# A change to a kernel

A Trainium2 kernel in Tile. Each change is traced through the code before it is run; then its result is given, and at the end why.

## The inputs

From the reference program:

~~~python
D_MODEL = 2048
BATCH = 1
SEQ = 256
DEPTH = 2
RET_HEADS = 8
RET_QK_DIM = D_MODEL // 16
RET_V_DIM = 2 * RET_QK_DIM
RET_QK_WIDTH = RET_HEADS * RET_QK_DIM
RET_V_WIDTH = RET_HEADS * RET_V_DIM
RET_CHUNK = 128
RET_ROT_BASE = 10000.0
SWA_HEAD_DIM = 64
SWA_Q_HEADS = D_MODEL // SWA_HEAD_DIM
SWA_KV_HEADS = 8
SWA_Q_WIDTH = SWA_Q_HEADS * SWA_HEAD_DIM
SWA_KV_WIDTH = SWA_KV_HEADS * SWA_HEAD_DIM
SWA_WINDOW = 128
SWA_BLOCK = 128
IN_SPLITS = (RET_QK_WIDTH, RET_QK_WIDTH, RET_V_WIDTH, RET_V_WIDTH,
             SWA_Q_WIDTH, SWA_KV_WIDTH, SWA_KV_WIDTH, SWA_Q_WIDTH,
             D_MODEL, D_MODEL)
IN_WIDTH = sum(IN_SPLITS)
EPS = 1e-6
kernel_name = "hybrid_retention_swa_sink_adaln"
_drawn_inputs = setup_inputs
def setup_inputs(seed: int = 0) -> dict:
    key = jax.random.key(seed)
    ks = jax.random.split(key, 14)
    d = D_MODEL
    f32 = jnp.float32
    nrm = lambda k, shape: jax.random.normal(k, shape, f32)
    return {
        "x": nrm(ks[0], (BATCH, SEQ, d)),
        "c": nrm(ks[1], (BATCH, d)),
        "norm_w": 1.0 + 0.02 * nrm(ks[2], (DEPTH, d)),
        "ada_w": nrm(ks[3], (DEPTH, d, 3 * d)) * (0.5 * d ** -0.5),
        "ada_b": 0.01 * nrm(ks[4], (DEPTH, 3 * d)),
        "w_in": nrm(ks[5], (DEPTH, d, IN_WIDTH)) * (d ** -0.5),
        "ret_gn_w": 1.0 + 0.02 * nrm(ks[6], (DEPTH, RET_V_WIDTH)),
        "attn_sinks": nrm(ks[7], (DEPTH, SWA_Q_HEADS)),
        "w_ret_o": nrm(ks[8], (DEPTH, RET_V_WIDTH, d)) * (RET_V_WIDTH ** -0.5),
        "w_swa_o": nrm(ks[9], (DEPTH, SWA_Q_WIDTH, d)) * (SWA_Q_WIDTH ** -0.5),
        "w_out": nrm(ks[10], (DEPTH, d, d)) * (d ** -0.5),
        "final_norm_w": 1.0 + 0.02 * nrm(ks[11], (d,)),
    }
def setup_inputs(seed=0):
    import zlib
    import numpy as np
    out = dict(_drawn_inputs(seed))
    spreads = {}
    factors = {'norm_w': 8.0, 'ada_b': 7.167, 'ret_gn_w': 8.0, 'attn_sinks': 8.0, 'final_norm_w': 2.909}
    for name, (base, spread) in spreads.items():
        noise = np.random.default_rng([zlib.crc32(name.encode()), seed]).standard_normal(out[name].shape)
        drawn = base * np.exp(spread * noise) if base else spread * noise
        out[name] = __import__('jax').numpy.asarray(drawn.astype(out[name].dtype))
    for name, factor in factors.items():
        out[name] = (out[name] * factor).astype(out[name].dtype)
    return out
~~~

## The kernel

This version passes the check below.

~~~python
from collections import deque
from contextlib import ExitStack
import numpy as np
import concourse.bass as bass
import concourse.tile as tile
from concourse import mybir
from concourse._compat import with_exitstack
F32 = mybir.dt.float32
F32R = mybir.dt.float32r
AF = mybir.ActivationFunctionType
ALU = mybir.AluOpType
PSUM = bass.MemoryType.PSUM
DRAM = bass.MemoryType.DRAM
P = 128
D = 2048
S = 256
L = 2
KT = D // P
NC = 512
TK = 2
EPS = 1e-6
RH, RD, RV = 8, 128, 256
QH, KVH, HD = 32, 8, 64
NEG = -1e30
SLICES = ((3, 4, 4, 5), (8, 8))
LOOKAHEAD = 3
STEP_BUDGET = 1.4
PE_ONLY = 0.05
RET_CHUNKS = [(kind, g) for g in range(4) for kind in ("qk", "rg", "rv")]
REST = ([("mr", c) for c in range(4)] + [("ro", c) for c in range(4)] + [("sk", 0), ("sv", 0)]
        + [(kind, g) for g in range(4) for kind in ("sq", "sg")] + [("ms", c) for c in range(4)]
        + [("so", c) for c in range(4)] + [("wo", c) for c in range(4)])
SEQ = RET_CHUNKS + REST
IN_SEQ = [c for c in SEQ if c[0] not in ("ro", "so", "wo")]
FEATURE_MAJOR = ("qk", "sq", "sk", "sg")
def column_order():
    off = np.cumsum([0, 1024, 1024, 2048, 2048, 2048, 512, 512, 2048, 2048])
    starts = dict(zip(("rq", "rk", "rv", "rg", "sq", "sk", "sv", "sg", "mr", "ms"), (int(o) for o in off)))
    def halves(base, g):
        first = [np.arange(base + RD * h, base + RD * h + 64) for h in (2 * g, 2 * g + 1)]
        return first + [a + 64 for a in first]
    return [np.concatenate(halves(starts["rq"], c) + halves(starts["rk"], c)) if kind == "qk"
            else starts[kind] + NC * c + np.arange(NC) for kind, c in IN_SEQ]
def slice_bounds(l):
    edges = np.cumsum((0,) + SLICES[l])
    return [(int(a), int(b)) for a, b in zip(edges[:-1], edges[1:])]
def ada_blocks():
    blocks = []
    for l in range(L):
        for s, (k0, k1) in enumerate(slice_bounds(l)):
            feats = np.arange(k0 * P, k1 * P)
            blocks.append((("mod", l, s), l, np.concatenate([feats, D + feats])))
        blocks.append((("gate", l), l, 2 * D + np.arange(D)))
    return blocks
@with_exitstack
def trunk(ctx: ExitStack, tc: tile.TileContext, x, cT, normT, adabT, win, wro, wso, wout, gnT, sinks, fnw,
          cosT, sinT, decayT, swamask, identc, adaw, out):
    nc = tc.nc
    DVE, ACT, PE, POOL, SP = nc.vector, nc.scalar, nc.tensor, nc.gpsimd, nc.sync
    def pool(name, bufs=1, **kw):
        return ctx.enter_context(tc.tile_pool(name=name, bufs=bufs, **kw))
    const, upool, rapool, sigpool = pool("const"), pool("upool"), pool("rapool"), pool("sigpool", 4)
    wpool, small = pool("wpool", 4), pool("small", 2)
    dpool = pool("dpool", space=DRAM)
    pmm, pat = pool("pmm", 2, space=PSUM), pool("pat", space=PSUM)
    def load_const(shape, src, name):
        t = const.tile(shape, F32, name=name)
        ACT.dma_start(out=t, in_=src)
        return t
    free_banks, bank_of = deque(range(4)), {}
    def bank():
        while not free_banks:
            for gen in list(active):
                if turn(gen) is None:
                    active.remove(gen)
        b = free_banks.popleft()
        t = pat.tile([P, 512], F32, name=f"ps{b}")
        bank_of[id(t)] = (b, t)
        return t
    def release(*tiles):
        for t in tiles:
            free_banks.append(bank_of.pop(id(t))[0])
    def banks(n):
        yield from until(lambda: len(free_banks) >= n)
        return [bank() for _ in range(n)]
    def mm(o, lhsT, rhs, start, stop):
        PE.matmul(o, lhsT=lhsT, rhs=rhs, start=start, stop=stop, skip_group_check=True)
    def mm3(o, lh, ll, rh, rl, first, last):
        mm(o, lh, rh, first, False)
        mm(o, lh, rl, False, False)
        mm(o, ll, rh, False, last)
    def tt(o, a, b, op):
        DVE.tensor_tensor(out=o, in0=a, in1=b, op=op)
    def split(hi, lo, src):
        ACT.activation(hi, src, AF.Copy)
        tt(lo, src, hi.bitcast(F32), ALU.subtract)
    def tokens(ps):
        return ps.rearrange("p (t n) -> p t n", t=2)
    def feats(ps):
        return ps.rearrange("p (f s) -> p f s", f=4)
    def act_tiles(source, name):
        return [tuple(source.tile([P, 4, S], F32R, name=f"{name}{part}{c}", bufs=1) for part in "hl") for c in range(4)]
    urgent, waiting, active = deque(), deque(), []
    state = {"width": 2, "credit": 0.0, "ada": None, "ada_left": 0}
    def turn(gen):
        try:
            return next(gen)
        except StopIteration:
            return None
    def run_background(budget):
        state["credit"] = min(state["credit"], 0.0) + budget
        pace[1] += pace[0]
        while pace[1] >= 1.0 and pace[2] not in done:
            pace[1] -= 1.0
            state["credit"] -= ada_turn()
        for _ in range(2):
            if urgent:
                cost = turn(urgent[0])
                if cost is None:
                    urgent.popleft()
                else:
                    state["credit"] -= cost
        while waiting and len(active) < state["width"]:
            active.append(waiting.popleft())
        for gen in list(active):
            if state["credit"] <= 0:
                break
            cost = turn(gen)
            while cost == PE_ONLY:
                cost = turn(gen)
            active.remove(gen)
            if cost is not None:
                active.append(gen)
                state["credit"] -= cost
    def flush():
        while urgent:
            cost = turn(urgent[0])
            if cost is None:
                urgent.popleft()
            elif cost == 0.0:
                for gen in list(active):
                    if turn(gen) is None:
                        active.remove(gen)
                while waiting and len(active) < state["width"]:
                    active.append(waiting.popleft())
    def drain():
        flush()
        while active or waiting:
            while waiting and len(active) < state["width"]:
                active.append(waiting.popleft())
            for gen in list(active):
                if turn(gen) is None:
                    active.remove(gen)
    def until(cond):
        while not cond():
            yield 0.0
    def broadcast_columns(row, cols):
        ps = bank()
        for f in range(4):
            b = small.tile([P, P], F32, name="bcast")
            DVE.tensor_scalar(out=b, in0=ones, scalar1=cols[:, f:f + 1], scalar2=None, op0=ALU.mult)
            mm(ps[:, f * P:(f + 1) * P], b, ident, f == 0, True)
        ACT.activation(row, ps, AF.Copy)
        release(ps)
    c_pad = sigpool.tile([P, D // 2], F32, name="sig"), sigpool.tile([P, D // 2], F32, name="sig")
    for i, t in enumerate(c_pad):
        POOL.memset(t, 0.0)
        SP.dma_start(out=t[0:1, :], in_=cT[i:i + 1, :])
    ident = load_const([P, P], identc, "ident")
    norm_t = load_const([P, L, KT], normT, "norm_t")
    adab_t = load_const([P, L, 48], adabT, "adab_t")
    ones = const.tile([P, P], F32, name="ones")
    DVE.memset(ones, 1.0)
    mhalf = const.tile([P, 2], F32, name="mhalf")
    DVE.memset(mhalf, -0.5)
    c_row = const.tile([P, D], F32, name="c_row")
    for i in range(4):
        ps = bank()
        mm(ps, ones, c_pad[i // 2][:, (i % 2) * NC:(i % 2 + 1) * NC], True, True)
        ACT.activation(c_row[:, i * NC:(i + 1) * NC], ps, AF.Silu)
        release(ps)
    shift = const.tile([P, L, KT], F32, name="shift")
    scale = const.tile([P, L, KT], F32, name="scale")
    gate = const.tile([P, L, KT], F32, name="gate")
    def ada_block(key, l, src):
        nf = src.shape[0]
        part = small.tile([P, 32, 2], F32, name="ada_part")
        for f in range(nf):
            for h in range(2):
                raw = state.get("ada_pool", wpool).tile([P, TK * NC], F32, name="w_raw")
                SP.dma_start(out=raw, in_=src[f, :, h * 1024:(h + 1) * 1024])
                DVE.tensor_tensor_reduce(out=raw, in0=raw, in1=c_row[:, h * 1024:(h + 1) * 1024], scale=1.0, scalar=0.0,
                                         op0=ALU.mult, op1=ALU.add, accum_out=part[:, f, h:h + 1])
                yield 1.25
        tot = small.tile([P, 32], F32, name="ada_tot")
        tt(tot[:, 0:nf], part[:, 0:nf, 0], part[:, 0:nf, 1], ALU.add)
        if key[0] == "gate":
            tt(gate[:, l, :], tot[:, 0:nf], adab_t[:, l, 32:48], ALU.add)
        else:
            k0, k1 = slice_bounds(l)[key[2]]
            n = k1 - k0
            tt(shift[:, l, k0:k1], tot[:, 0:n], adab_t[:, l, k0:k1], ALU.add)
            tt(scale[:, l, k0:k1], tot[:, n:nf], adab_t[:, l, 16 + k0:16 + k1], ALU.add)
            DVE.scalar_tensor_tensor(out=scale[:, l, k0:k1], in0=scale[:, l, k0:k1], scalar=1.0,
                                     in1=norm_t[:, l, k0:k1], op0=ALU.add, op1=ALU.mult)
        yield 0.3
        done.add(key)
    done = set()
    ada_queue = deque()
    pace = [0.0, 0.0, None]
    def ada_turn():
        while ada_queue:
            cost = turn(ada_queue[0])
            if cost is not None:
                return cost
            ada_queue.popleft()
        return 0.0
    def ada_pace(key, steps_left):
        units = 2 * blocks[key].shape[0] + 1
        pace[:] = [units / steps_left, 0.0, key]
    def ada_finish(key):
        while key not in done and ada_turn():
            pass
    weights = {"ro": wro, "so": wso, "wo": wout}
    def source(l, kind, c):
        return weights[kind][l, c] if kind in weights else win[l, IN_SEQ.index((kind, c))]
    def slice_order(l, s):
        return RET_CHUNKS[::-1] if (len(SLICES[l]) - s) % 2 == 0 else RET_CHUNKS
    tasks = []
    for l in range(L):
        tasks += [(l, chunk, k0, k1) for s, (k0, k1) in enumerate(slice_bounds(l)) for chunk in slice_order(l, s)]
        tasks += [(l, chunk, 0, KT) for chunk in REST]
    steps = [(n, k, min(TK, k1 - k)) for n, (l, chunk, k0, k1) in enumerate(tasks) for k in range(k0, k1, TK)]
    progress = {"prep": 0, "step": 0, "task": 0}
    ready = {}
    def prep(upto):
        while progress["prep"] < min(upto, len(steps)):
            i = progress["prep"]
            n, k, nk = steps[i]
            raw = wpool.tile([P, TK * NC], F32, name="w_raw")[:, 0:nk * NC]
            SP.dma_start(out=raw.rearrange("p (k c) -> p k c", k=nk), in_=source(tasks[n][0], *tasks[n][1])[:, k:k + nk, :])
            if tasks[n][1] == ("wo", 3) and k < KT // 2:
                hi = rapool.tile([P, TK * NC], F32R, name=f"ral{k // TK}", bufs=1)
                lo = sigpool.tile([P, TK * NC], F32R, name="sig")
            else:
                hi = wpool.tile([P, TK * NC], F32R, name="w_hi")[:, 0:nk * NC]
                lo = wpool.tile([P, TK * NC], F32R, name="w_lo")[:, 0:nk * NC]
            split(hi, lo, raw)
            ready[i] = (hi, lo)
            progress["prep"] += 1
    def gemm(act, ps=None):
        n = progress["task"]
        l, (kind, c), k0, k1 = tasks[n]
        progress["task"] += 1
        fresh = ps is None
        if fresh:
            ps = pmm.tile([P, 1024], F32, name="ps_mm")
        while progress["step"] < len(steps) and steps[progress["step"]][0] == n:
            i = progress["step"]
            progress["step"] += 1
            ahead = LOOKAHEAD
            if (kind, c) == ("wo", 2):
                ahead += steps[i][1] // (2 * TK)
            prep(i + 1 + ahead)
            hi, lo = ready.pop(i)
            _, k, nk = steps[i]
            for j in range(nk):
                kk = k + j
                ah, al = (a[:, kk % 4, :] for a in act[kk // 4])
                first, last = fresh and kk == k0, kk == k1 - 1
                ks = slice(j * NC, (j + 1) * NC)
                passes = ((ah, hi), (al, hi), (ah, lo))
                if kind in FEATURE_MAJOR:
                    for f in range(4):
                        for m, (a, w) in enumerate(passes):
                            mm(ps[:, f * S:(f + 1) * S], w[:, j * NC + f * P:j * NC + (f + 1) * P], a,
                               first and m == 0 and f % 2 == 0, last and m == 2)
                else:
                    for t in range(2):
                        for m, (a, w) in enumerate(passes):
                            mm(ps[:, t * 512:(t + 1) * 512], a[:, t * P:(t + 1) * P], w[:, ks],
                               first and m == 0, last and m == 2)
            run_background(STEP_BUDGET * nk / TK)
        flush()
        return ps
    def gemm_halves(act, finish):
        n, base = progress["task"], progress["step"]
        progress["task"] += 1
        ps = pmm.tile([P, 1024], F32, name="ps_mm")
        count = KT // TK
        for t in range(2):
            for x in range(count):
                i = base + (x if t == 0 else (x + count // 2) % count)
                prep(min(i + 2 + LOOKAHEAD, base + count) if t == 0 else base + count + (x + 1 if x < count // 2 else 0))
                hi, lo = ready[i]
                for j in range(TK):
                    kk = steps[i][1] + j
                    ah, al = (a[:, kk % 4, t * P:(t + 1) * P] for a in act[kk // 4])
                    for m, (a, w) in enumerate(((ah, hi), (al, hi), (ah, lo))):
                        mm(ps[:, t * NC:(t + 1) * NC], a, w[:, j * NC:(j + 1) * NC],
                           x == 0 and j == 0 and m == 0, x == count - 1 and j == TK - 1 and m == 2)
                if t == 0:
                    run_background(STEP_BUDGET / 2)
            finish(t, ps)
        for i in range(base, base + count):
            ready.pop(i)
        progress["step"] = base + count
    def square_sums(h, sums, n, t):
        junk = bank()
        ACT.activation(junk, h[:, t, :], AF.Square, accum_out=sums[t][:, n:n + 1])
        release(junk)
    def sum_tiles():
        return [small.tile([P, 4], F32, name=f"sums{t}") for t in range(2)]
    def rstd_tokens(sums, t):
        v = small.tile([P, 1], F32, name=f"rs_v{t}")
        DVE.tensor_reduce(out=v, in_=sums[t], axis=mybir.AxisListType.X, op=ALU.add)
        DVE.tensor_scalar(out=v, in0=v, scalar1=1.0 / D, scalar2=EPS, op0=ALU.mult, op1=ALU.add)
        r = small.tile([P, 1], F32, name=f"rs_r{t}")
        POOL.tensor_tensor(out=r, in0=v, in1=mhalf[:, 0:1], op=ALU.pow)
        return r
    def transposed(h, i, ps=None):
        ps = bank() if ps is None else ps
        for j in range(2):
            for t in range(2):
                PE.transpose(ps[:, j * S + t * P:j * S + (t + 1) * P], h[:, t, (2 * i + j) * P:(2 * i + j + 1) * P], ident)
        return ps
    def modulate(l, u_parts, k, src):
        u = small.tile([P, 2, S], F32, name="u32")
        n = src.shape[-1] // S
        for j in range(n):
            ACT.activation(u[:, j, :], src[:, j * S:(j + 1) * S], AF.Identity, bias=shift[:, l, k + j:k + j + 1],
                           scale=scale[:, l, k + j:k + j + 1])
        hi, lo = u_parts[k // 4]
        split(hi[:, k % 4:k % 4 + n, :], lo[:, k % 4:k % 4 + n, :], u[:, 0:n, :])
    late = {}
    keep = {}
    def ret_inputs(pl, g):
        qk, rg, rv = (keep.pop((kind, g)) for kind in ("qk", "rg", "rv"))
        yield from until(lambda: done_heads[0] >= 2 * (g - 1) and (g == 0 or ("ret", g - 1) in keep))
        bc = [P, 2, S]
        made = []
        for src in range(2):
            a = feats(qk)[:, 2 * src:2 * src + 2, :]
            tc_ = pl.tile(bc, F32, name="rot_c", bufs=1)
            tt(tc_, a, late["cos"].unsqueeze(1).broadcast_to(bc), ALU.mult)
            ts_ = pl.tile(bc, F32, name="rot_s", bufs=1)
            tt(ts_, a, late["sin"].unsqueeze(1).broadcast_to(bc), ALU.mult)
            yield 1.2
            r32 = pl.tile(bc, F32, name="rot", bufs=2)
            for j in range(2):
                js = slice(64 * j, 64 * j + 64)
                tt(r32[0:64, j, :], tc_[js, 0, :], ts_[js, 1, :], ALU.subtract)
                tt(r32[64:128, j, :], tc_[js, 1, :], ts_[js, 0, :], ALU.add)
            yield 1.4
            hi = pl.tile(bc, F32R, name="rqh" if src == 0 else "rkh", bufs=2)
            lo = pl.tile(bc, F32R, name="rql" if src == 0 else "rkl", bufs=2)
            split(hi, lo, r32)
            made.append((hi, lo))
            yield 0.6
        yield from until(lambda: done_pv[0] >= 2 * g)
        vh = pl.tile([P, 2, NC], F32R, name="rvh", bufs=1)
        vl = pl.tile([P, 2, NC], F32R, name="rvl", bufs=1)
        split(vh, vl, tokens(rv))
        sg = pl.tile([P, 2, NC], F32, name="rgs", bufs=2)
        ACT.activation(sg, tokens(rg), AF.Silu)
        dec = pl.tile([P, 2, 384], F32, name="dec", bufs=1)
        SP.dma_start(out=dec, in_=decayT[g])
        yield 1.2
        keep["ret", g] = (made, (vh, vl), sg, dec)
    done_heads, done_pv = [0], [0]
    lanes = deque(range(2))
    def ret_head(pl, l, g, j, r_parts):
        yield from until(lambda: ("ret", g) in keep and lanes)
        lane = lanes.popleft()
        def tmp(shape, dtype, name):
            return pl.tile(shape, dtype, name=f"{name}{lane}", bufs=1)
        ((qh, ql), (kh, kl)), (vh, vl), sg, dec = keep["ret", g]
        (ps,) = yield from banks(1)
        for b in (1, 0):
            bs = slice(b * P, (b + 1) * P)
            mm3(ps[:, (1 - b) * S:(2 - b) * S], kh[:, j, bs], kl[:, j, bs], qh[:, j, :], ql[:, j, :], b == 1, True)
        yield PE_ONLY
        s32 = tmp([P, 384], F32, "s32")
        tt(s32, ps[:, P:512], dec[:, j, :], ALU.mult)
        release(ps)
        sh, sl = tmp([P, 384], F32R, "sh"), tmp([P, 384], F32R, "sl")
        split(sh, sl, s32)
        yield 1.0
        (pr,) = yield from banks(1)
        es = slice(j * RV, (j + 1) * RV)
        first = True
        for n, m, b in ((0, 0, slice(P, 2 * P)), (1, 0, slice(2 * P, 3 * P)), (1, 1, slice(0, P))):
            mm3(pr[:, n * RV:(n + 1) * RV], sh[:, b], sl[:, b], vh[:, m, es], vl[:, m, es], first, m == n)
            first = False
        done_pv[0] += 1
        yield PE_ONLY
        st, mv = tmp([P, 2, 6], F32, "bst"), tmp([P, 2, 2], F32, "bmv")
        for n in range(2):
            DVE.bn_stats(out=st[:, n, :], in_=pr[:, n * RV:(n + 1) * RV])
            DVE.bn_aggr(out=mv[:, n, :], in_=st[:, n, :])
        ve = tmp([P, 2], F32, "ve")
        DVE.tensor_scalar(out=ve, in0=mv[:, :, 1], scalar1=EPS, scalar2=None, op0=ALU.add)
        rs = tmp([P, 2], F32, "rs")
        POOL.tensor_tensor(out=rs, in0=ve, in1=mhalf, op=ALU.pow)
        yield 1.1
        nm = tmp([P, 2], F32, "nm")
        DVE.scalar_tensor_tensor(out=nm, in0=mv[:, :, 0], scalar=-1.0, in1=rs, op0=ALU.mult, op1=ALU.mult)
        rn = tmp([P, 2, RV], F32, "rn")
        for n in range(2):
            ACT.activation(rn[:, n, :], pr[:, n * RV:(n + 1) * RV], AF.Identity, bias=nm[:, n:n + 1], scale=rs[:, n:n + 1])
        release(pr)
        yield 0.1
        tt(rn, rn, sg[:, :, es], ALU.mult)
        yield 0.6
        (pt,) = yield from banks(1)
        transposed(rn, 0, pt)
        yield PE_ONLY
        hi, lo = r_parts[g]
        for e in range(2):
            gn = late["gn"][:, l, 4 * g + 2 * j + e:4 * g + 2 * j + e + 1]
            src = pt[:, e * S:(e + 1) * S]
            o = hi[:, 2 * j + e, :]
            ACT.activation(o, src, AF.Copy, scale=gn)
            DVE.scalar_tensor_tensor(out=lo[:, 2 * j + e, :], in0=src, scalar=gn, in1=o.bitcast(F32),
                                     op0=ALU.mult, op1=ALU.subtract)
        release(pt)
        lanes.append(lane)
        done_heads[0] += 1
        yield 1.0
    def k_parts(pl, ps):
        kh = pl.tile([P, KVH, S], F32R, name="skh", bufs=1)
        kl = pl.tile([P, KVH, S], F32R, name="skl", bufs=1)
        a = feats(ps)
        for par in range(2):
            for b in range(2):
                src = a[64 * par:64 * par + 64, 2 * b:2 * b + 2, :]
                hs = slice(4 * b + par, 4 * b + par + 3, 2)
                ACT.activation(kh[0:64, hs, :], src, AF.Copy)
                ACT.activation(kh[64:128, hs, :], src, AF.Copy)
                for o in (0, 64):
                    tt(kl[o:o + 64, hs, :], src, kh[0:64, hs, :].bitcast(F32), ALU.subtract)
                yield 1.3
        keep["sk"] = (kh, kl)
    def sv_parts(pl, ps):
        v = pl.tile([P, 2, KVH, 2, HD], F32R, name="svs", bufs=1)
        for t in range(2):
            src = tokens(ps)[:, t, :].rearrange("p (h d) -> p h d", h=KVH)
            ACT.activation(v[:, t, :, 0, :], src, AF.Copy)
            tt(v[:, t, :, 1, :], src, v[:, t, :, 0, :].bitcast(F32), ALU.subtract)
            yield 0.7
        keep["sv"] = v
    scored, attended = [0], [0]
    def q_parts(pl, g, ps):
        yield from until(lambda: scored[0] >= 2 * g)
        q = pl.tile([P, 8, S], F32R, name="sqs", bufs=1)
        a = feats(ps)
        for b in range(2):
            for par in range(2):
                src = a[64 * par:64 * par + 64, 2 * b:2 * b + 2, :]
                hs = slice(4 * b + par, 4 * b + par + 3, 2)
                ACT.activation(q[0:64, hs, :], src, AF.Copy, scale=HD ** -0.5)
                DVE.scalar_tensor_tensor(out=q[64:128, hs, :], in0=src, scalar=HD ** -0.5,
                                         in1=q[0:64, hs, :].bitcast(F32), op0=ALU.mult, op1=ALU.subtract)
                yield 0.65
        keep["sq", g] = q
    KEYS = (slice(0, P), slice(P, 3 * P))
    def swa_head(pl, l, g, kv, a_parts):
        yield from until(lambda: ("sq", g) in keep and "sk" in keep and "sv" in keep and lanes)
        lane = lanes.popleft()
        def tmp(shape, dtype, name):
            return pl.tile(shape, dtype, name=f"{name}{lane}", bufs=1)
        q, (kh, kl), v, mask = keep["sq", g], keep["sk"], keep["sv"], late["mask"]
        kvh = 2 * g + kv
        p, mx = tmp([P, 4, 384], F32, "sp"), tmp([P, 2, 4], F32, "smx")
        for blk in range(2):
            scores = yield from banks(2)
            for h2, sc in enumerate(scores):
                for i in range(2):
                    lq = q[:, 4 * kv + 2 * h2 + i, blk * P:(blk + 1) * P]
                    mm(sc[:, i * S:(i + 1) * S], lq, kh[:, kvh, :], i == 0, False)
                    mm(sc[:, i * S:(i + 1) * S], lq, kl[:, kvh, :], False, True)
            if blk == 1:
                scored[0] += 1
            yield PE_ONLY
            w = P * (blk + 1)
            for h in range(4):
                i = h % 2
                DVE.tensor_tensor_reduce(out=p[:, h, KEYS[blk]], in0=scores[h // 2][:, i * S:i * S + w], in1=mask[:, KEYS[blk]],
                                         scale=1.0, scalar=NEG, op0=ALU.add, op1=ALU.max, accum_out=mx[:, blk, h:h + 1])
            release(*scores)
            yield 1.6
        hh = slice(4 * kvh, 4 * kvh + 4)
        bc = [P, 2, 4]
        nm = tmp(bc, F32, "snm")
        DVE.scalar_tensor_tensor(out=nm, in0=mx, scalar=-1.0, in1=late["nsink"][:, l, hh].unsqueeze(1).broadcast_to(bc),
                                 op0=ALU.mult, op1=ALU.min)
        es = tmp(bc, F32, "ses")
        tt(es, nm, late["sink"][:, l, hh].unsqueeze(1).broadcast_to(bc), ALU.add)
        yield 0.2
        ACT.activation(es, es, AF.Exp)
        sm = tmp(bc, F32, "ssm")
        for blk in range(2):
            for h in range(4):
                ACT.activation(p[:, h, KEYS[blk]], p[:, h, KEYS[blk]], AF.Exp, bias=nm[:, blk, h:h + 1], scale=1.0,
                               accum_out=sm[:, blk, h:h + 1])
            yield 1.9
        rc = tmp(bc, F32, "src")
        tt(rc, sm, es, ALU.add)
        DVE.reciprocal(out=rc, in_=rc)
        for h in range(4):
            ACT.activation(p[:, h, KEYS[0]], p[:, h, KEYS[0]], AF.Copy, scale=rc[:, 0, h:h + 1])
        tt(p[:, :, KEYS[1]], p[:, :, KEYS[1]], rc[:, 1, :].unsqueeze(2).broadcast_to([P, 4, 2 * P]), ALU.mult)
        yield 1.5
        yield from until(lambda: attended[0] >= 2 * g)
        if kv == 0:
            keep["a32", g] = pl.tile([P, 4, S], F32, name="a32", bufs=1)
        yield from until(lambda: ("a32", g) in keep)
        a32 = keep["a32", g]
        for blk, keys in ((0, (0,)), (1, (1, 2))):
            po = None
            for n, c0 in enumerate(keys):
                (pt,) = yield from banks(1)
                for h in range(4):
                    PE.transpose(pt[:, h * P:(h + 1) * P], p[:, h, c0 * P:(c0 + 1) * P], ident)
                yield PE_ONLY
                ph, plo = tmp([P, 512], F32R, "ph"), tmp([P, 512], F32R, "pl")
                split(ph, plo, pt)
                release(pt)
                yield 0.7
                if po is None:
                    (po,) = yield from banks(1)
                lv = v[:, max(c0 - 1, 0), kvh, :, :]
                for m, part in enumerate((ph, plo)):
                    mm(po, lv, part, n == 0 and m == 0, n == len(keys) - 1 and m == 1)
                yield PE_ONLY
            low = pl.tile([64, 4, P], F32, name="atmp", bufs=1)
            pv = po.rearrange("p (h s) -> p h s", h=4)
            ACT.activation(low, pv[64:128], AF.Copy)
            for par in range(2):
                tt(a32[64 * par:64 * par + 64, 2 * kv:2 * kv + 2, blk * P:(blk + 1) * P],
                   pv[0:64, par::2, :], low[:, par::2, :], ALU.add)
            release(po)
            yield 0.8
        lanes.append(lane)
        done.add(("pv", l, g, kv))
        if all(("pv", l, g, i) in done for i in range(2)):
            yield from until(lambda: ("sg", g) in keep)
            tt(a32, a32, feats(keep.pop(("sg", g))), ALU.mult)
            split(*a_parts[g], a32)
            attended[0] += 2
            yield 2.4
    def gate_tile(kind, c, ps, func):
        t = sigpool.tile([P, 1024], F32, name="sig")
        ACT.activation(t, ps, func)
        keep[kind, c] = t
    def merge_first(c, ps):
        y = keep.pop(("mr", c))
        tt(y, ps, y, ALU.mult)
        state["credit"] -= 1.2
        SP.dma_start(out=y1d[c], in_=tokens(y))
    def merge_second(pl, c, ps, m_parts):
        yield from until(lambda: c == 0 or ("merged", c - 1) in keep)
        y1 = pl.tile([P, 1024], F32, name="stage", bufs=2)
        SP.dma_start(out=tokens(y1), in_=y1d[c])
        y = keep.pop(("ms", c))
        tt(y, ps, y, ALU.mult)
        tt(y, y, y1, ALU.add)
        yield 2.4
        for i in range(2):
            (pt,) = yield from banks(1)
            transposed(tokens(y), i, pt)
            yield PE_ONLY
            hi, lo = m_parts[c]
            split(hi[:, 2 * i:2 * i + 2, :], lo[:, 2 * i:2 * i + 2, :], pt.rearrange("p (f s) -> p f s", f=2))
            release(pt)
            yield 0.7
        keep["merged", c] = True
    hres = [dpool.tile([P, 2, NC], F32, name=f"hres{c}") for c in range(4)]
    y1d = [dpool.tile([P, 2, NC], F32, name=f"y1d{c}") for c in range(4)]
    blocks = dict(zip([b[0] for b in ada_blocks()], adaw))
    def ada_enqueue(key):
        ada_queue.append(ada_block(key, key[1], blocks[key]))
    for key in [b[0] for b in ada_blocks() if b[0][:2] == ("mod", 0)]:
        ada_enqueue(key)
    for key in [("gate", 0), ("mod", 1, 0), ("mod", 1, 1), ("gate", 1)]:
        ada_enqueue(key)
    def xpart(c):
        return x.rearrange("(t p) d -> p t d", p=P)[:, :, c * NC:(c + 1) * NC]
    def lift(s, n):
        k0, k1 = slice_bounds(0)[s]
        made = []
        for k in range(k0 + n, min(k0 + n + 2, k1)):
            ps = bank()
            for t in range(2):
                PE.transpose(ps[:, t * P:(t + 1) * P], xt[k // 4][:, t, (k % 4) * P:(k % 4 + 1) * P], ident)
            made.append((k, ps))
        return made
    with tc.tile_pool(name="start", bufs=1) as sp, tc.tile_pool(name="adaraw", bufs=8) as state["ada_pool"]:
        xt = [sp.tile([P, 2, NC], F32, name=f"x{c}") for c in range(4)]
        sums = sum_tiles()
        for _ in range(4):
            ada_turn()
        for c in range(4):
            SP.dma_start(out=xt[c], in_=xpart(c))
            for t in range(2):
                square_sums(xt[c], sums, c, t)
        r = [rstd_tokens(sums, t) for t in range(2)]
        def normalise(c):
            for t in range(2):
                ACT.activation(xt[c][:, t, :], xt[c][:, t, :], AF.Copy, scale=r[t])
        normalise(0)
        first = lift(0, 0) + lift(0, 2)
        for _ in range(4 * SLICES[0][0] - 6):
            ada_turn()
        prep(1)
        ada_finish(("mod", 0, 0))
        late["gn"] = load_const([P, L, KT], gnT, "gn_t")
        late["cos"] = load_const([P, S], cosT, "cos_t")
        late["sin"] = load_const([P, S], sinT, "sin_t")
        late["mask"] = load_const([P, 384], swamask, "mask_t")
        sk = const.tile([P, L, QH], F32, name="sink_t")
        SP.dma_start(out=sk, in_=sinks.rearrange("l h -> (l h)").partition_broadcast(P))
        late["sink"] = sk
        late["nsink"] = const.tile([P, L, QH], F32, name="nsink_t")
        DVE.tensor_scalar(out=late["nsink"], in0=sk, scalar1=-1.0, scalar2=None, op0=ALU.mult)
        u_parts = act_tiles(upool, "u")
        for k, ps in first:
            modulate(0, u_parts, k, ps[:, 0:S])
            release(ps)
        for c in range(1, 4):
            normalise(c)
        accs = {}
        def sliced(l, s, n):
            chunk = slice_order(l, s)[n]
            ps = gemm(u_parts, held_ps.pop(chunk, None))
            if s + 1 < len(SLICES[l]) and n >= len(RET_CHUNKS) - 2:
                held_ps[chunk] = ps
            elif chunk not in accs:
                kind, g = chunk
                src = sigpool if kind == "rv" else rapool
                nm = "sig" if kind == "rv" else f"ra{'h' if kind == 'qk' else 'l'}{g}"
                accs[chunk] = src.tile([P, 1024], F32, name=nm, **({} if kind == "rv" else {"bufs": 1}))
                ACT.activation(accs[chunk], ps, AF.Copy)
            else:
                tt(accs[chunk], ps, accs[chunk], ALU.add)
                state["credit"] -= 1.2
        held_ps = {}
        for s in range(len(SLICES[0]) - 1):
            ada_pace(("mod", 0, s + 1), 10 * -(-SLICES[0][s] // TK) - 1)
            for n in range(len(RET_CHUNKS)):
                sliced(0, s, n)
                if n == 9:
                    ada_finish(("mod", 0, s + 1))
                if n == 10:
                    for i in range(0, SLICES[0][s + 1], 2):
                        for k, ps in lift(s + 1, i):
                            modulate(0, u_parts, k, ps[:, 0:S])
                            release(ps)
    del state["ada_pool"]
    for l in range(L):
        done_heads[0] = done_pv[0] = scored[0] = attended[0] = 0
        keep.clear()
        with tc.tile_pool(name=f"ret{l}", bufs=1) as pl:
            if l > 0:
                accs = {}
                held = [pl.tile([P, 4, S], F32, name="rgs", bufs=2).rearrange("p f s -> p (f s)") for _ in range(2)]
                ada_finish(("mod", l, 0))
                u_parts = act_tiles(upool, "u")
                for i in range(8):
                    ps = transposed(h[i // 2], i % 2)
                    if i < 4:
                        modulate(l, u_parts, 2 * i, ps)
                    else:
                        ACT.activation(held[(i - 4) // 2][:, (i % 2) * 512:(i % 2 + 1) * 512], ps, AF.Copy)
                    release(ps)
                ada_pace(("mod", l, 1), 10 * SLICES[l][0] // TK - 1)
                for n in range(len(RET_CHUNKS)):
                    sliced(l, 0, n)
                    if n == 9:
                        ada_finish(("mod", l, 1))
                    if n == 10:
                        for i in range(4):
                            modulate(l, u_parts, 8 + 2 * i, held[i // 2][:, (i % 2) * 512:(i % 2 + 1) * 512])
            pace[0] = 0.0
            state["width"] = 3
            r_parts = [None] * 4
            def group_inputs(g):
                yield from ret_inputs(pl, g)
                r_parts[g] = tuple(rapool.tile([P, 4, S], F32R, name=f"ra{part}{g}", bufs=1) for part in "hl")
            for n, chunk in enumerate(RET_CHUNKS):
                sliced(l, len(SLICES[l]) - 1, n)
                keep[chunk] = accs[chunk]
                if chunk[0] == "rv":
                    g = chunk[1]
                    waiting.append(group_inputs(g))
                    for j in range(2):
                        waiting.append(ret_head(pl, l, g, j, r_parts))
            pace[:] = [0.2, 0.0, None]
            for c in range(4):
                ps = gemm(u_parts)
                gate_tile("mr", c, ps, AF.Sigmoid)
            drain()
            pace[0] = 0.45
            for c in range(4):
                ps = gemm(r_parts)
                merge_first(c, ps)
            drain()
        with tc.tile_pool(name=f"swa{l}", bufs=1) as pl:
            a_parts = act_tiles(rapool, "ra")
            urgent.append(k_parts(pl, gemm(u_parts)))
            urgent.append(sv_parts(pl, gemm(u_parts)))
            pace[0] = 0.25
            for g in range(4):
                ps = gemm(u_parts)
                urgent.append(q_parts(pl, g, ps))
                for kv in range(2):
                    waiting.append(swa_head(pl, l, g, kv, a_parts))
                ps = gemm(u_parts)
                gate_tile("sg", g, ps, AF.Silu)
            for c in range(4):
                ps = gemm(u_parts)
                gate_tile("ms", c, ps, AF.Sigmoid)
            drain()
        with tc.tile_pool(name=f"out{l}", bufs=1) as pl:
            m_parts = act_tiles(pl, "m")
            state["width"] = 3
            for c in range(4):
                ps = gemm(a_parts)
                waiting.append(merge_second(pl, c, ps, m_parts))
            drain()
            ada_finish(("gate", l))
            last = l == L - 1
            h = [rapool.tile([P, 2, NC], F32, name=f"rah{c}", bufs=1) for c in range(4)]
            sums = sum_tiles()
            if last:
                fn = pl.tile([P, D], F32, name="fn")
                SP.dma_start(out=fn, in_=fnw.partition_broadcast(P))
            for c in range(4):
                cs = slice(c * NC, (c + 1) * NC)
                bc = [P, 2, NC]
                res = pl.tile(bc, F32, name="stage", bufs=2)
                SP.dma_start(out=res, in_=xpart(c) if l == 0 else hres[c])
                gr = pl.tile([P, NC], F32, name="gr", bufs=2)
                broadcast_columns(gr, gate[:, l, 4 * c:4 * c + 4])
                def residual(t, ps, c=c, gr=gr, res=res):
                    o = h[c][:, t, :]
                    tt(o, ps[:, t * NC:(t + 1) * NC], gr, ALU.mult)
                    tt(o, o, res[:, t, :], ALU.add)
                    square_sums(h[c], sums, c, t)
                    if not last:
                        SP.dma_start(out=hres[c][:, t, :], in_=o)
                    if c < 3:
                        if last:
                            tt(o, o, fn[:, c * NC:(c + 1) * NC], ALU.mult)
                        return
                    r = rstd_tokens(sums, t)
                    for i in (0, 3, 1, 2) if last else range(4):
                        o = h[i][:, t, :]
                        if last and i == 3:
                            DVE.scalar_tensor_tensor(out=o, in0=o, scalar=r, in1=fn[:, i * NC:(i + 1) * NC],
                                                     op0=ALU.mult, op1=ALU.mult)
                        elif i % 2 == 0:
                            DVE.tensor_scalar(out=o, in0=o, scalar1=r, scalar2=None, op0=ALU.mult)
                        else:
                            ACT.activation(o, o, AF.Copy, scale=r)
                        if last:
                            SP.dma_start(out=out[t * P:(t + 1) * P, i * NC:(i + 1) * NC], in_=o)
                if c < 3:
                    ps = gemm(m_parts)
                    for t in range(2):
                        residual(t, ps)
                else:
                    gemm_halves(m_parts, residual)
def tables():
    half = RD // 2
    inv = (np.float32(1.0) / (np.float32(10000.0) ** np.linspace(0.0, 1.0, half, dtype=np.float32))).astype(np.float32)
    ang = (np.arange(S, dtype=np.float32)[None, :] * inv[:, None]).astype(np.float32)
    cos = np.cos(ang.astype(np.float64)).astype(np.float32)
    sin = np.sin(ang.astype(np.float64)).astype(np.float32)
    gamma = 1.0 - 2.0 ** (-5.0 - np.arange(RH, dtype=np.float64))
    i = np.arange(P)
    rel = i[None, :] - i[:, None]
    dec = np.zeros((4, P, 2, 384))
    for h in range(RH):
        diag = np.where(rel >= 0, gamma[h] ** np.maximum(rel, 0), 0.0)
        off = gamma[h] ** (P + rel)
        dec[h // 2, :, h % 2, :] = np.concatenate([diag, diag, off], axis=1)
    dec *= RD ** -0.5
    q, k = i[:, None], np.arange(2 * P)[None, :]
    first = np.where(q >= i[None, :], 0.0, NEG)
    dist = q + P - k
    second = np.where((dist >= 0) & (dist < P), 0.0, NEG)
    return dict(cosT=np.concatenate([cos, cos]), sinT=np.concatenate([sin, sin]), decayT=dec.astype(np.float32),
                swamask=np.concatenate([first, second], axis=1).astype(np.float32), identc=np.eye(P, dtype=np.float32))
def columns(a, *lead):
    a = np.asarray(a).reshape(*lead, -1, P)
    return np.moveaxis(a, -1, 0)
def chunked(w, cols):
    w = np.asarray(w)
    return np.stack([np.stack([rows(w[l][:, c]) for c in cols]) for l in range(L)])
def rows(w):
    return w.reshape(KT, P, -1).transpose(1, 0, 2)
ARGS = ["x", "cT", "normT", "adabT", "win", "wro", "wso", "wout", "gnT", "sinks", "fnw",
        "cosT", "sinT", "decayT", "swamask", "identc"]
def kernel(**inputs):
    import concourse.bacc as bacc
    from concourse.bass_utils import run_bass_kernel_spmd
    plain = [np.arange(NC * c, NC * (c + 1)) for c in range(4)]
    ada_w = np.asarray(inputs["ada_w"])
    ada = [ada_w[l][:, cols].T.reshape(-1, P, D) for _, l, cols in ada_blocks()]
    host = dict(
        x=np.asarray(inputs["x"])[0],
        cT=np.asarray(inputs["c"]).reshape(2, D // 2),
        normT=columns(inputs["norm_w"], L),
        adabT=columns(inputs["ada_b"], L),
        win=chunked(inputs["w_in"], column_order()),
        wro=chunked(inputs["w_ret_o"], plain),
        wso=chunked(inputs["w_swa_o"], plain),
        wout=chunked(inputs["w_out"], plain),
        gnT=columns(inputs["ret_gn_w"], L),
        sinks=np.asarray(inputs["attn_sinks"]),
        fnw=np.asarray(inputs["final_norm_w"]),
        **tables(),
    )
    names = ARGS + [f"ada{i}" for i in range(len(ada))]
    host.update({f"ada{i}": a for i, a in enumerate(ada)})
    nc = bacc.Bacc("TRN2", target_bir_lowering=False, num_devices=1)
    arrays, args = {}, []
    for name in names:
        a = np.ascontiguousarray(host[name])
        arrays[f"in_{name}"] = a
        args.append(nc.dram_tensor(f"in_{name}", a.shape, mybir.dt.from_np(a.dtype), kind="ExternalInput").ap())
    out = nc.dram_tensor("out_0", (S, D), F32, kind="ExternalOutput").ap()
    with tile.TileContext(nc) as tc:
        trunk(tc, *args[:len(ARGS)], args[len(ARGS):], out)
    res = run_bass_kernel_spmd(nc, [arrays], core_ids=[0])
    return res.results[0]["out_0"].reshape(1, S, D)
~~~

## The check

Each version is built for the chip and then run in the instruction-level simulator with its race detector on. The run must end, and the outputs must be finite and agree with the reference within bounds. A version can fail by a data race, a semaphore race, a deadlock, NaN or inf, wrong values, a read of memory that it has not written, or a refusal by the build. The simulator fills memory that was never written with NaN and refuses most reads of bytes that still belong to an earlier tile. Tile gives a tile its slot at its first write; tiles of one tag take their slots in the order in which the code first writes them, while other ready work may be reordered; a deadlock over slots is found when the kernel is built.

## Change 1, to the kernel above

~~~diff
--- before.py
+++ after.py
@@ -49,12 +49,13 @@
     for l in range(L):
         for s, (k0, k1) in enumerate(slice_bounds(l)):
             feats = np.arange(k0 * P, k1 * P)
-            blocks.append((("mod", l, s), l, np.concatenate([feats, D + feats])))
+            both = np.stack([feats.reshape(-1, P), D + feats.reshape(-1, P)], axis=1)
+            blocks.append((("mod", l, s), l, both.reshape(-1)))
         blocks.append((("gate", l), l, 2 * D + np.arange(D)))
     return blocks
 @with_exitstack
-def trunk(ctx: ExitStack, tc: tile.TileContext, x, cT, normT, adabT, win, wro, wso, wout, gnT, sinks, fnw,
-          cosT, sinT, decayT, swamask, identc, adaw, out):
+def trunk(ctx: ExitStack, tc: tile.TileContext, x, c2, earlyc, latec, win, wro, wso, wout, sinks, fnw, decayT,
+          adaw, out):
     nc = tc.nc
     DVE, ACT, PE, POOL, SP = nc.vector, nc.scalar, nc.tensor, nc.gpsimd, nc.sync
     def pool(name, bufs=1, **kw):
@@ -63,10 +64,6 @@
     wpool, small = pool("wpool", 4), pool("small", 2)
     dpool = pool("dpool", space=DRAM)
     pmm, pat = pool("pmm", 2, space=PSUM), pool("pat", space=PSUM)
-    def load_const(shape, src, name):
-        t = const.tile(shape, F32, name=name)
-        ACT.dma_start(out=t, in_=src)
-        return t
     free_banks, bank_of = deque(range(4)), {}
     def bank():
         while not free_banks:
@@ -165,10 +162,11 @@
     c_pad = sigpool.tile([P, D // 2], F32, name="sig"), sigpool.tile([P, D // 2], F32, name="sig")
     for i, t in enumerate(c_pad):
         POOL.memset(t, 0.0)
-        SP.dma_start(out=t[0:1, :], in_=cT[i:i + 1, :])
-    ident = load_const([P, P], identc, "ident")
-    norm_t = load_const([P, L, KT], normT, "norm_t")
-    adab_t = load_const([P, L, 48], adabT, "adab_t")
+        SP.dma_start(out=t[0:1, :], in_=c2[i:i + 1, :])
+    early = const.tile([P, P + 4 * L * KT], F32, name="early")
+    ident = early[:, 0:P]
+    norm_t = early[:, P:P + L * KT].rearrange("p (l k) -> p l k", l=L)
+    adab_t = early[:, P + L * KT:].rearrange("p (l k) -> p l k", l=L)
     ones = const.tile([P, P], F32, name="ones")
     DVE.memset(ones, 1.0)
     mhalf = const.tile([P, 2], F32, name="mhalf")
@@ -182,28 +180,27 @@
     shift = const.tile([P, L, KT], F32, name="shift")
     scale = const.tile([P, L, KT], F32, name="scale")
     gate = const.tile([P, L, KT], F32, name="gate")
+    nwb = const.tile([P, L, KT], F32, name="nwb")
     def ada_block(key, l, src):
-        nf = src.shape[0]
-        part = small.tile([P, 32, 2], F32, name="ada_part")
-        for f in range(nf):
-            for h in range(2):
-                raw = state.get("ada_pool", wpool).tile([P, TK * NC], F32, name="w_raw")
-                SP.dma_start(out=raw, in_=src[f, :, h * 1024:(h + 1) * 1024])
-                DVE.tensor_tensor_reduce(out=raw, in0=raw, in1=c_row[:, h * 1024:(h + 1) * 1024], scale=1.0, scalar=0.0,
-                                         op0=ALU.mult, op1=ALU.add, accum_out=part[:, f, h:h + 1])
-                yield 1.25
-        tot = small.tile([P, 32], F32, name="ada_tot")
-        tt(tot[:, 0:nf], part[:, 0:nf, 0], part[:, 0:nf, 1], ALU.add)
         if key[0] == "gate":
-            tt(gate[:, l, :], tot[:, 0:nf], adab_t[:, l, 32:48], ALU.add)
+            cols = [(gate[:, l, k:k + 1], adab_t[:, l, 32 + k:33 + k], 1.0) for k in range(KT)]
         else:
             k0, k1 = slice_bounds(l)[key[2]]
-            n = k1 - k0
-            tt(shift[:, l, k0:k1], tot[:, 0:n], adab_t[:, l, k0:k1], ALU.add)
-            tt(scale[:, l, k0:k1], tot[:, n:nf], adab_t[:, l, 16 + k0:16 + k1], ALU.add)
-            DVE.scalar_tensor_tensor(out=scale[:, l, k0:k1], in0=scale[:, l, k0:k1], scalar=1.0,
-                                     in1=norm_t[:, l, k0:k1], op0=ALU.add, op1=ALU.mult)
-        yield 0.3
+            cols = []
+            for k in range(k0, k1):
+                cols += [(shift[:, l, k:k + 1], adab_t[:, l, k:k + 1], 1.0),
+                         (scale[:, l, k:k + 1], nwb[:, l, k:k + 1], norm_t[:, l, k:k + 1])]
+        part = small.tile([P, 32], F32, name="ada_part")
+        for f in range(0, len(cols), 2):
+            for h in range(2):
+                for i in (f, f + 1):
+                    dst, init, factor = cols[i]
+                    raw = state.get("ada_pool", wpool).tile([P, TK * NC], F32, name="w_raw")
+                    SP.dma_start(out=raw, in_=src[i, :, h * 1024:(h + 1) * 1024])
+                    DVE.tensor_tensor_reduce(out=raw, in0=raw, in1=c_row[:, h * 1024:(h + 1) * 1024], scale=factor,
+                                             scalar=part[:, i:i + 1] if h else init, op0=ALU.mult, op1=ALU.add,
+                                             accum_out=dst if h else part[:, i:i + 1])
+                    yield 1.25
         done.add(key)
     done = set()
     ada_queue = deque()
@@ -216,7 +213,7 @@
             ada_queue.popleft()
         return 0.0
     def ada_pace(key, steps_left):
-        units = 2 * blocks[key].shape[0] + 1
+        units = 2 * blocks[key].shape[0]
         pace[:] = [units / steps_left, 0.0, key]
     def ada_finish(key):
         while key not in done and ada_turn():
@@ -598,8 +595,11 @@
     with tc.tile_pool(name="start", bufs=1) as sp, tc.tile_pool(name="adaraw", bufs=8) as state["ada_pool"]:
         xt = [sp.tile([P, 2, NC], F32, name=f"x{c}") for c in range(4)]
         sums = sum_tiles()
-        for _ in range(4):
+        for n in range(4):
             ada_turn()
+            if n == 0:
+                SP.dma_start(out=early, in_=earlyc)
+                DVE.scalar_tensor_tensor(out=nwb, in0=adab_t[:, :, 16:32], scalar=1.0, in1=norm_t, op0=ALU.add, op1=ALU.mult)
         for c in range(4):
             SP.dma_start(out=xt[c], in_=xpart(c))
             for t in range(2):
@@ -610,14 +610,13 @@
                 ACT.activation(xt[c][:, t, :], xt[c][:, t, :], AF.Copy, scale=r[t])
         normalise(0)
         first = lift(0, 0) + lift(0, 2)
-        for _ in range(4 * SLICES[0][0] - 6):
-            ada_turn()
+        ada_finish(("mod", 0, 0))
         prep(1)
-        ada_finish(("mod", 0, 0))
-        late["gn"] = load_const([P, L, KT], gnT, "gn_t")
-        late["cos"] = load_const([P, S], cosT, "cos_t")
-        late["sin"] = load_const([P, S], sinT, "sin_t")
-        late["mask"] = load_const([P, 384], swamask, "mask_t")
+        lates = const.tile([P, L * KT + 2 * S + 384], F32, name="lates")
+        SP.dma_start(out=lates, in_=latec)
+        late["gn"] = lates[:, 0:L * KT].rearrange("p (l k) -> p l k", l=L)
+        late["cos"], late["sin"] = lates[:, L * KT:L * KT + S], lates[:, L * KT + S:L * KT + 2 * S]
+        late["mask"] = lates[:, L * KT + 2 * S:]
         sk = const.tile([P, L, QH], F32, name="sink_t")
         SP.dma_start(out=sk, in_=sinks.rearrange("l h -> (l h)").partition_broadcast(P))
         late["sink"] = sk
@@ -790,8 +789,8 @@
     first = np.where(q >= i[None, :], 0.0, NEG)
     dist = q + P - k
     second = np.where((dist >= 0) & (dist < P), 0.0, NEG)
-    return dict(cosT=np.concatenate([cos, cos]), sinT=np.concatenate([sin, sin]), decayT=dec.astype(np.float32),
-                swamask=np.concatenate([first, second], axis=1).astype(np.float32), identc=np.eye(P, dtype=np.float32))
+    return dict(cos=np.concatenate([cos, cos]), sin=np.concatenate([sin, sin]), decay=dec.astype(np.float32),
+                mask=np.concatenate([first, second], axis=1).astype(np.float32), ident=np.eye(P, dtype=np.float32))
 def columns(a, *lead):
     a = np.asarray(a).reshape(*lead, -1, P)
     return np.moveaxis(a, -1, 0)
@@ -800,27 +799,26 @@
     return np.stack([np.stack([rows(w[l][:, c]) for c in cols]) for l in range(L)])
 def rows(w):
     return w.reshape(KT, P, -1).transpose(1, 0, 2)
-ARGS = ["x", "cT", "normT", "adabT", "win", "wro", "wso", "wout", "gnT", "sinks", "fnw",
-        "cosT", "sinT", "decayT", "swamask", "identc"]
+ARGS = ["x", "c2", "earlyc", "latec", "win", "wro", "wso", "wout", "sinks", "fnw", "decayT"]
 def kernel(**inputs):
     import concourse.bacc as bacc
     from concourse.bass_utils import run_bass_kernel_spmd
     plain = [np.arange(NC * c, NC * (c + 1)) for c in range(4)]
     ada_w = np.asarray(inputs["ada_w"])
     ada = [ada_w[l][:, cols].T.reshape(-1, P, D) for _, l, cols in ada_blocks()]
+    table = tables()
     host = dict(
         x=np.asarray(inputs["x"])[0],
-        cT=np.asarray(inputs["c"]).reshape(2, D // 2),
-        normT=columns(inputs["norm_w"], L),
-        adabT=columns(inputs["ada_b"], L),
+        c2=np.asarray(inputs["c"]).reshape(2, D // 2),
+        earlyc=np.concatenate([table["ident"]] + [columns(inputs[n], L).reshape(P, -1) for n in ("norm_w", "ada_b")], axis=1),
+        latec=np.concatenate([columns(inputs["ret_gn_w"], L).reshape(P, -1)] + [table[n] for n in ("cos", "sin", "mask")], axis=1),
         win=chunked(inputs["w_in"], column_order()),
         wro=chunked(inputs["w_ret_o"], plain),
         wso=chunked(inputs["w_swa_o"], plain),
         wout=chunked(inputs["w_out"], plain),
-        gnT=columns(inputs["ret_gn_w"], L),
         sinks=np.asarray(inputs["attn_sinks"]),
         fnw=np.asarray(inputs["final_norm_w"]),
-        **tables(),
+        decayT=table["decay"],
     )
     names = ARGS + [f"ada{i}" for i in range(len(ada))]
     host.update({f"ada{i}": a for i, a in enumerate(ada)})
~~~

### Trace

1. The diff, in order.
- `ada_blocks`: "mod" columns are interleaved per feature tile, shift then scale.
- `trunk` signature: `c2`, `earlyc` and `latec` replace the separate constants, and `load_const` goes.
- `early`, a `const` tile of [128, 128 + 4·2·16] = [128, 256] fp32, holds `ident`, `norm_t` and `adab_t` as views. No DMA stands at its declaration.
- New `nwb` [128, 2, 16] in `const`.
- `ada_block`: the `tot` sums go. The reduce takes pointer operands for `scalar` and `scale` and writes `shift`, `scale` or `gate` directly. The final `yield 0.3` goes.
- `ada_pace`: the unit count loses its 1.
- Start block: the DMA into `early` and the op making `nwb` run after `ada_turn()` number 0.
- `ada_finish(("mod", 0, 0))` now stands before `prep(1)`. `lates` [128, 928] replaces four tiles.
- Host: tables renamed and concatenated.

2. Column order. `feats.reshape(-1, P)` for slice 0 of layer 0 (k0=0, k1=3) is [3, 128]. The stack on axis 1 gives [3, 2, 128], and the flat order is shift 0, scale 0, shift 1, scale 1, shift 2, scale 2. In `ada_block`, `cols` is built as `[(shift k), (scale k)]` for each k, so index i of `cols` matches `src[i]`. For the 8-wide slices there are 16 entries, and for the gate 16; all are even, so `for i in (f, f + 1)` never runs over, and `part` with 32 columns is wide enough. Indexing agrees.

3. Arithmetic of the new reduce. The half h=0 stores init + factor·sum0 in `part[:, i:i+1]`; the half h=1 starts from that and stores it + factor·sum1 in `dst`. For a scale column this gives norm·(sum0+sum1) + `nwb`, where `nwb` is (adab + 1)·norm. The old form was (tot + adab + 1)·norm, the same value. For shift and gate, factor is 1.0 and init is the bias. This holds if `scalar` seeds the reduction, as the old 0.0 with add and NEG with max fit. The Trainium skill's page on scalar operands allows [P, 1] fp32 operands of one dtype on this engine; whether this particular builder call takes them is not printed.

4. Packed layouts. `early`: identity in 0:128, norm in 128:160 (2·16), ada_b in 160:256 (2·48). `columns(...)` returns [128, 2, k], so `reshape(P, -1)` orders by l then k, and `rearrange("p (l k) -> p l k", l=L)` undoes it. `lates`: gn 32, cos 256, sin 256, mask 384, total 928, against slices 0:32, 32:288, 288:544, 544:928. Both agree. The bytes in `const` are the old ones repacked plus 128 bytes for `nwb`, so no space concern arises.

5. Who writes `early`, and before which read? The only writer is `SP.dma_start(out=early, in_=earlyc)` inside `if n == 0:`, and it follows `ada_turn()` in the loop body. Code between the declaration and the loop: the four `c_row` matmuls use `ones` and `c_pad`, not `ident`; `ada_enqueue` only creates generators, whose bodies have not started; `hres` and `y1d` are declarations; `lift` is only defined. So nothing before the loop reads `early`.

6. Loop trip n = 0, by hand. `ada_turn()` calls `turn(ada_queue[0])`, which is the first `next` on the generator for ("mod", 0, 0). Its body runs up to the first `yield 1.25`. The key is not "gate", so k0, k1 = 0, 3 and `cols[0]` = (`shift[:, 0, 0:1]`, `adab_t[:, 0, 0:1]`, 1.0). Then f=0, h=0, i=0: `raw` is allocated from the `adaraw` pool, the DMA loads `src[0, :, 0:1024]`, and the reduce is issued with `scalar=part[:, i:i + 1] if h else init`. As h is 0, the operand is `init`, that is `early[:, 160:161]`. Only after that instruction does the `yield` return control to the loop.

7. Does anything defer that read? Argument evaluation is immediate and the instruction is recorded at that call. The write by the DMA is recorded afterwards, so the order that dependency tracking gives the pair is read before write: the DMA has to wait for the reduce, not the reverse. A tile receives its slot at its first write, and at this read `early` has had none. On any schedule the reduce takes bytes nobody has written, and `part[:, 0:1]` would carry them on into `shift[:, 0, 0:1]`.

8. The later trips. After n=0, `nwb` is computed from `adab_t` and `norm_t`, both recorded after the DMA. Trip n=1 resumes with i=1, reading `nwb[:, 0, 0:1]` and `norm_t[:, 0, 0:1]`: written. Trip n=2 is h=1, i=0, seeded by `part[:, 0:1]`, and trip n=3 is h=1, i=1. The next turn has f=2 and reads `adab_t[:, 0, 1:2]`, also written by then. So precisely one read precedes the load. `lift(0, 0)`, which uses `ident`, comes later.

9. Generator end. With the last `yield 0.3` gone, `done.add(key)` runs on the turn after the last reduce. `turn` returns None, the queue pops, and `ada_turn` runs the first unit of the next block before returning 1.25. `ada_finish` then sees the key in `done` and stops. Two `ada_part` slots cover the overlap of adjacent blocks. For the last block `ada_turn` returns 0.0 after `done.add`, which also ends the loop. The block sequence is intact.

10. Move of `prep(1)`. It now follows `ada_finish(("mod", 0, 0))`, and its `w_raw` comes from `wpool` while the ada tiles come from `adaraw`, so no slot order between them changes. `lates` is loaded before `late["cos"]`, `late["gn"]` and `late["mask"]` have any reader, since those start in the `ret` and `swa` phases. These places close.

11. Weighing. The fault in steps 6 and 7 is certain and sits at the first adaptive-scale instruction. It could show as a refusal of a tile without a slot when the kernel is built, or as NaN in `shift`, but by nature it is a read of memory never written. The pointer forms of `scale` and `scalar` remain a smaller risk of a build refusal. The forecast is a failure by an unwritten read of `early`.

Verdict before the run: it reads memory that it has not written, or goes out of bounds (chance of passing: 4 in 100).

### Result

The version read memory that it had not written, or went out of bounds.

~~~text
RuntimeError: Attempt to read data for sbuf tensor early_87 (id: 8) accessed memory that's uninitialized
~~~

## Trying a fix

Steps 6 and 7 found this fault: the message's `early_87` is the tile `early`, read through `init` before `SP.dma_start(out=early, in_=earlyc)` is recorded. A repair must put that load ahead of the first `ada_turn()`; swapping the two keeps the packed load.

~~~diff
--- before.py
+++ after.py
@@ -597,8 +597,8 @@
         sums = sum_tiles()
         for n in range(4):
-            ada_turn()
             if n == 0:
                 SP.dma_start(out=early, in_=earlyc)
                 DVE.scalar_tensor_tensor(out=nwb, in0=adab_t[:, :, 16:32], scalar=1.0, in1=norm_t, op0=ALU.add, op1=ALU.mult)
+            ada_turn()
         for c in range(4):
             SP.dma_start(out=xt[c], in_=xpart(c))
~~~

The load and `nwb` now precede every read of `early`, so each bias, norm and identity view has a recorded writer. No tile is added and four turns still run. The failed run stopped at an uninitialized read, not at a refusal of the pointer operands. What remains is whether `scale` and `scalar` combine as step 3 assumes; if the seed were scaled too, values would be wrong. A pass is likely. Chance of passing: 88 in 100.

The patched version passed the check.

The pass confirms that the load now precedes its first reader; that was not run on a chip. This cures the fault and keeps the packed constants and seeded reduces. It gives up issuing the first `src[0, :, 0:1024]` load ahead of `early` on the `SP` queue. "must put that load ahead of the first `ada_turn()`" is too strong: the load need only be recorded before the first reader of `early`, and in the failed version that was the first reduce, issued inside that turn. "The load and `nwb` now precede every read of `early`" is inexact: the op that makes `nwb` is itself the first read of `early` in the patched version, and it follows the load.

## Why change 1 failed

A tile's bytes should have a writer earlier in program order than their first reader: dependency tracking orders a write recorded after a read behind it, and the check bans most unwritten reads, this reduce's read of `init` among them. Before the change, `load_const` filled `adab_t` at its declaration, and it was read only after a block's sums. A chip would be harmed too: `shift[:, 0, 0:1]` would start from whatever SBUF held, with no later bias add. That was not run.

The trace in hindsight. Steps 6 and 7 decided it and hold: the first `next` reaches the operand `init`, and the read is recorded ahead of the write. Step 3 left open whether the builder takes [P, 1] operands for `scale` and `scalar`, and step 11 kept that as a smaller risk of refusal. The patched version keeps these operands and passes, so the builder accepts them and the values agree in the simulator; that settles nothing for a chip. Step 11 also allowed a build refusal or NaN in `shift` as the symptom; the simulator's refusal of the read itself came first.

To carry over. When a load is moved below code that advances a generator, or a generator comes to read the loaded tile earlier, run the generator by hand through every turn that precedes the load and list every operand it reads, seeds and scales included. No bytes that the load writes may be in that list unless an earlier instruction wrote them.
